# A change to a kernel

A Trainium2 kernel in Tile. Each change is traced through the code before it is run; then its result is given, and at the end why.

## The inputs

From the reference program:

~~~python
D_MODEL = 1024
BATCH = 1
SEQ = 512
DEPTH = 1
HEAD_DIM = 64
N_Q_HEADS = 8
N_KV_HEADS = 2
Q_GROUP = N_Q_HEADS // N_KV_HEADS
ATTN_WIDTH = N_Q_HEADS * HEAD_DIM
KV_WIDTH = N_KV_HEADS * HEAD_DIM
WINDOW = 128
ATTN_BLOCK = 128
ROPE_DIM = HEAD_DIM // 4
ROPE_THETA = 500000.0
N_G_HEADS = 8
G_HEAD_DIM = 64
GMLP_WIDTH = N_G_HEADS * G_HEAD_DIM
CHUNK = 128
MIX_WIDTH = ATTN_WIDTH + GMLP_WIDTH
IN_WIDTH = ATTN_WIDTH + 2 * KV_WIDTH + 2 * GMLP_WIDTH
SPLITS = (ATTN_WIDTH, ATTN_WIDTH + KV_WIDTH, ATTN_WIDTH + 2 * KV_WIDTH,
          ATTN_WIDTH + 2 * KV_WIDTH + GMLP_WIDTH)
N_EXPERTS = 32
TOP_K = 4
D_EXPERT = D_MODEL
SWIGLU_LIMIT = 7.0
SWIGLU_ALPHA = 1.702
EXPERT_BLOCK = 256
LN_EPS = 1e-5
DEEPNORM_ALPHA = (2.0 * DEPTH) ** 0.25
DEEPNORM_BETA = (8.0 * DEPTH) ** -0.25
kernel_name = "hybrid_swa_sink_gmlp_moe_deepnorm"
_first_inputs = setup_inputs
_narrow_inputs = setup_inputs
~~~

The reference program's inputs, by name, type and shape:

~~~text
x: float32 [1, 512, 1024]
positions: int32 [1, 512]
ln_in_g: float32 [1024]
ln_in_b: float32 [1024]
w_in: float32 [1, 1024, 1792]
b_in: float32 [1, 1792]
sinks: float32 [1, 8]
gn_g: float32 [1, 64]
gn_b: float32 [1, 64]
w_s: float32 [1, 8, 128, 128]
b_s: float32 [1, 8, 128]
w_out: float32 [1, 1024, 1024]
b_out: float32 [1, 1024]
ln1_g: float32 [1, 1024]
ln1_b: float32 [1, 1024]
w_router: float32 [1, 1024, 32]
b_router: float32 [1, 32]
w_gate_up: float32 [1, 32, 1024, 2048]
b_gate_up: float32 [1, 32, 2048]
w_down: float32 [1, 32, 1024, 1024]
b_down: float32 [1, 32, 1024]
ln2_g: float32 [1, 1024]
ln2_b: float32 [1, 1024]
~~~

## The kernel

This version passes the check below. Parts that the changes do not touch are left out, as marked.

~~~python
import math
from contextlib import ExitStack, contextmanager
import numpy as np
import concourse.bass as bass
import concourse.tile as tile
from concourse import mybir
from concourse._compat import with_exitstack
from concourse.masks import make_identity
F32 = mybir.dt.float32
F32R = mybir.dt.float32r
BF = mybir.dt.bfloat16
I32 = mybir.dt.int32
U32 = mybir.dt.uint32
U8 = mybir.dt.uint8
AF = mybir.ActivationFunctionType
OP = mybir.AluOpType
AX = mybir.AxisListType
PSUM = bass.MemoryType.PSUM
P = 128
D = 1024
S = 512
T = S // P
KT = D // P
HD = 64
NQ = 8
NKV = 2
E = 32
TOPK = 4
EPS = 1e-5
ALPHA = 2.0 ** 0.25
MAGIC = 12582912.0
NEG = -1e30
NRING_A = 3
NRING_B = 4
NSPLIT = 6
FM = 23
NPOOL = 6
LOOK = 4
INV_FREQ = [float(v) for v in np.float32(500000.0) ** (-np.arange(0, 16, 2, dtype=np.float32) / np.float32(16))]
def _bits(v, n):
    m, e = math.frexp(v)
    return math.ldexp(round(math.ldexp(m, n)), e - n)
# ... lines 43 to 52 left out
PIF = 3.1415925
PLAN = "L SS SS X SS SS X SS SS " + "L " * 13 + "SS SS"
@with_exitstack
def kernel_body(ctx: ExitStack, tc: tile.TileContext, x, pos, gb_in, w_in, b_in, sinks,
# ... lines 57 to 59 left out
    def rows(ap, n):
        return bass.AP(tensor=ap.tensor, offset=ap.offset, ap=[[0, P], [1, n]])
    const = ctx.enter_context(tc.tile_pool(name="const", bufs=1))
    ring = ctx.enter_context(tc.tile_pool(name="ring", bufs=NRING_A, reuse_waits="tile"))
    split = ctx.enter_context(tc.tile_pool(name="split", bufs=NSPLIT))
    dram = ctx.enter_context(tc.tile_pool(name="dram", bufs=1, space=bass.MemoryType.DRAM))
    h1d = dram.tile([S, D], F32, name="h1d")
    keep = ctx.enter_context(tc.tile_pool(name="keep", bufs=1))
    late = ExitStack()
    psp = ExitStack()
    ps = [psp.enter_context(tc.tile_pool(name="psp", bufs=1, space=PSUM))]
    def ps_pair(tag):
        return ps[0].tile([P, 2, 512], F32, name=tag)
    def ps_one():
        return ps[0].tile([P, 512], F32, name="accA", bufs=T)
    def ps_acc():
        return ps[0].tile([P, 2, 512], F32, name="acc", bufs=3)
    def ps_m():
        return ps[0].tile([P, 512], F32, name="misc", bufs=2)
    rings = [(ring, NRING_A)]
    turn = [0]
    def ring_tile(shape):
        if len(rings) == 1:
            return ring.tile(shape, F32, name="raw")
        i = turn[0]
        turn[0] = (i + 1) % (NRING_A + NRING_B)
        return rings[0 if i < NRING_A else 1][0].tile(shape, F32, name="raw")
    def load_w(src):
        raw = ring_tile([P, 4, 512])
        nc.sync.dma_start(out=raw, in_=src)
        return raw
    @contextmanager
    def in_order():
        traced = nc.cur_bb.bb.instructions
        n = len(traced)
        yield
        last = {}
        for i in traced[n:]:
            if i.engine in last:
                tc.add_manual_dep(i, last[i.engine].name, mybir.DependencyInfo(
                    mybir.DependencyClass.NoSync, mybir.DependencyReason.DATA), reason="in_order")
            last[i.engine] = i
    lo_turn = [0, 1 << 30, 3]
    def split_half(src, eng=None):
        hi = split.tile([P, 2, 512], F32R, name="hi")
        lo = split.tile([P, 2, 512], F32R, name="lo")
        nc.scalar.copy(out=hi, in_=src)
        lo_turn[0] += 1
        late_ = lo_turn[0] - lo_turn[1]
        eng = eng or nc.gpsimd if eng or 0 <= lo_turn[0] - FM < NPOOL or (lo_turn[0] % 5 in (1, 3) if late_ < 0 else late_ == lo_turn[2]) else nc.vector
        eng.tensor_sub(lo, src, hi)
        return hi, lo
    class Stream:
        def __init__(self):
            self.raw, self.parts, self.taken, self.done = [], {}, 0, 0
        def add(self, raw):
            self.raw.append(raw)
        def take(self, look=LOOK, eng=None):
            q = self.taken
            self.taken += 1
            while self.done <= q + look and self.done < 2 * len(self.raw):
                raw = self.raw[self.done // 2]
                self.parts[self.done] = split_half(raw[:, 2 * (self.done % 2):2 * (self.done % 2) + 2], eng)
                self.done += 1
            return self.parts.pop(q)
    stream = Stream()
    def neg_rsqrt(pool, dst, src, shape, scale, tag):
        w = pool.tile([P, 3] + shape, F32, name=tag, bufs=2)
        a, y, z = w[:, 0], w[:, 1], w[:, 2]
        vec = nc.vector
        vec.tensor_scalar(a, src, scale, EPS, op0=OP.mult, op1=OP.add)
# ... lines 131 to 140 left out
    def finish(pool, mv, n):
        rb = pool.tile([P, 2, n], F32, name="rb%d" % n, bufs=2)
        neg_rsqrt(pool, rb[:, 0], mv[:, :, 1], [n], 1.0, "nr%d" % n)
        nc.vector.tensor_mul(rb[:, 1], mv[:, :, 0], rb[:, 0])
        nc.vector.tensor_scalar(rb[:, 0], rb[:, 0], -1.0, None, op0=OP.mult)
        return rb[:, 0], rb[:, 1]
    ident = const.tile([P, P], F32)
    make_identity(nc, ident)
    hn = keep.tile([P, T, D], F32, name="hn")
    with ExitStack() as pc:
        def rpool(stack, name, bufs):
            return stack.enter_context(tc.tile_pool(name=name, bufs=bufs, side="right", reuse_waits="tile"))
# ... lines 153 to 160 left out
        gbt = pst.tile([16, P], F32, name="gbt")
        post = pst.tile([P, T], I32, name="post")
# ... lines 163 to 170 left out
        ones = pst.tile([P, P], F32, name="ones")
        nc.gpsimd.memset(ones, 1.0)
        mlow = pin.tile([P, P], F32, name="mlow")
        nc.gpsimd.affine_select(out=mlow, in_=ones, pattern=[[1, P]], compare_op=OP.is_ge, fill=0.0,
                                base=0, channel_multiplier=-1)
        mup = pin.tile([P, P], F32, name="mup")
        nc.gpsimd.affine_select(out=mup, in_=ones, pattern=[[-1, P]], compare_op=OP.is_gt, fill=0.0,
                                base=0, channel_multiplier=1)
        msel = pin.tile([P, P], U8, name="msel")
        tril = pin.tile([P, P], F32, name="tril")
# ... lines 181 to 183 left out
        inv = pst.tile([P, 8], F32, name="inv")
        for i in range(8):
            nc.gpsimd.memset(inv[:, i:i + 1], INV_FREQ[i])
        raw_kv = ring.tile([P, 4, 512], F32, name="raw")
# ... lines 188 to 190 left out
        bin_t = pin.tile([P, 768], F32, name="bin")
        nc.sync.dma_start(out=bin_t, in_=rows(b_in, 768))
        bg_raw = pst.tile([33, D], F32, name="bgr")
# ... lines 194 to 197 left out
        sink_t = pin.tile([P, NQ], F32, name="sink")
        bst = pin.tile([P, NQ], F32, name="bst")
        gng = pin.tile([P, HD], F32, name="gng")
        gnb = pin.tile([P, HD], F32, name="gnb")
        wst = pin.tile([P, NQ, P], F32, name="wst")
        for dst, src in ((sink_t, rows(sinks, NQ)), (bst, b_sT), (gng, rows(gn_g, HD)), (gnb, rows(gn_b, HD)), (wst, w_sT)):
# ... lines 204 to 206 left out
        bo = pin.tile([P, D], F32, name="bo")
# ... lines 208 to 215 left out
        for raw in raws:
# ... lines 217 to 219 left out
        gb = pst.tile([P, 2, KT], F32, name="gb")
        nc.vector.tensor_copy(gb.rearrange("p a k -> p (a k)"), gbp[:, 0:16])
        tT = pw.tile([P, 2, KT, S], F32R, name="tT")
        def split_T(src_p, k):
            nc.scalar.copy(out=tT[:, 0, k], in_=src_p)
            nc.vector.tensor_sub(tT[:, 1, k], src_p, tT[:, 0, k])
        def three(o, t, k, hi, lo, first, last):
            a = tT[:, 0, k, t * P:(t + 1) * P]
            b = tT[:, 1, k, t * P:(t + 1) * P]
            nc.tensor.matmul(o, lhsT=a, rhs=hi, start=first, stop=False)
            nc.tensor.matmul(o, lhsT=a, rhs=lo, start=False, stop=False)
            nc.tensor.matmul(o, lhsT=b, rhs=hi, start=False, stop=last)
        st = {}
        def bn(t, j):
            if t not in st:
                st[t] = wk.tile([P, 2, 6], F32, name="st%d" % t, bufs=1)
            nc.vector.bn_stats(st[t][:, j], hn[:, t, j * 512:(j + 1) * 512])
        def norm_in(ts):
            mv = wk.tile([P, len(ts), 2], F32, name="mv%d" % len(ts))
            for j, t in enumerate(ts):
                nc.vector.bn_aggr(mv[:, j], st[t])
            r, b = finish(wk, mv, len(ts))
            for j, t in enumerate(ts):
                nc.vector.tensor_scalar(hn[:, t], hn[:, t], r[:, j:j + 1], b[:, j:j + 1], op0=OP.mult, op1=OP.add)
        def turn_in(ts, q, eng):
# ... lines 245 to 248 left out
            hf = pst.tile([P, kn, n * P], F32, name="hf%d" % n, bufs=2)
# ... lines 250 to 266 left out
        def query(t, q):
            hi, lo = wq[q]
            for j in range(2):
                k = 2 * q + j
                three(accq[t], t, k, hi[:, j], lo[:, j], k == 0, k == KT - 1)
        def keyval(t, q):
            hi, lo = (w.rearrange("p a b -> p (a b)").rearrange("p (k n) -> p k n", n=256) for w in wkv[q])
            for j in range(4):
                k = 4 * q + j
                three(akv[:, t], t, k, hi[:, j], lo[:, j], k == 0, k == KT - 1)
        def rotary():
            posf = pst.tile([P, T], F32, name="posf")
            nc.gpsimd.tensor_copy(posf, post)
            ang = pst.tile([P, T, 8], F32, name="ang")
# ... lines 281 to 283 left out
            NA = T * 8
            trm = pst.tile([P, 3, NA], F32, name="trm")
            mq = pst.tile([P, 4, NA], F32, name="mq")
            v = nc.gpsimd
            pr = pst.tile([P, 3, NA], F32, name="pr")
            def mul_add(a, n, c):
                p = pr if len(a.shape) == 3 else pr[:, 0]
                v.tensor_scalar(p, n, c, None, op0=OP.mult)
                v.tensor_add(a, a, p)
            def rnd(dst, src, scale):
                v.tensor_scalar(dst, src, scale, MAGIC, op0=OP.mult, op1=OP.add)
                v.tensor_scalar(dst, dst, -MAGIC, None, op0=OP.add)
# ... lines 296 to 302 left out
            nred = pst.tile([P, 3, NA], F32, name="nred")
            def reduce(a, n):
                rnd(n, a, 1.0 / PI2)
                for cc in (C1, C2, C3):
                    mul_add(a, n, -cc)
# ... lines 308 to 318 left out
        with in_order():
# ... lines 320 to 330 left out
            query(0, 0)
            wq.append(stream.take(0, nc.gpsimd))
            wq.append(stream.take(0, nc.gpsimd))
            query(0, 1)
            lo = turn_in([1], 0, "v")
# ... lines 336 to 342 left out
            query(1, 0)
            wkv.append(stream.take(0, nc.vector))
            wkv.append(stream.take(0, nc.vector))
            angles = rotary()
            bn(3, 0)
# ... lines 348 to 355 left out
            sc = pin.tile([P, 2, T, 8], F32, name="sc")
# ... lines 357 to 362 left out
            bg = pin.tile([33, D], F32R, name="bg")
            nc.scalar.copy(out=bg, in_=bg_raw)
            nc.vector.tensor_sub(bg[32:33], bg_raw[32:33], bg[32:33])
            oner = pin.tile([33, P], F32R, name="oner")
            nc.scalar.copy(out=oner, in_=ones[0:33])
        p0.close()
        pa = pi.enter_context(ExitStack())
        att = rpool(pa, "att", 1)
        qk = pin.tile([P, T, 640], F32, name="qk")
        vt = pin.tile([P, T, 128], F32, name="vt")
        gu = pin.tile([P, T, 512], F32, name="gu")
        gv = pin.tile([P, T, 512], F32, name="gv")
        gvh = gv.rearrange("p t (h d) -> p t h d", d=HD)
        kT = att.tile([P, NKV, 2, S], F32R, name="kT")
        def rope(t0, c0, nh):
            ap = qk[:, t0:t0 + 2, c0:c0 + nh * HD].rearrange("p t (h d) -> p t h d", d=HD)
            sh = [P, 2, nh, 8]
            sb, cb = (sc[:, j, t0:t0 + 2, None, :].to_broadcast(sh) for j in range(2))
            r = pin.tile([P, 4] + sh[1:], F32, name="rp%d" % nh)
            a, b = ap[:, :, :, 0:8], ap[:, :, :, 8:16]
            nc.vector.tensor_mul(r[:, 0], a, cb)
            nc.vector.tensor_mul(r[:, 1], b, sb)
            nc.vector.tensor_mul(r[:, 2], b, cb)
            nc.vector.tensor_mul(r[:, 3], a, sb)
            nc.vector.tensor_sub(a, r[:, 0], r[:, 1])
            nc.vector.tensor_add(b, r[:, 2], r[:, 3])
        def bias_q(t):
            nc.vector.tensor_add(qk[:, t, 0:512], accq[t], bin_t[:, 0:512])
        def bias_kv(t):
            nc.vector.tensor_add(qk[:, t, 512:640], akv[:, t, 0:128], bin_t[:, 512:640])
            nc.vector.tensor_add(vt[:, t], akv[:, t, 128:256], bin_t[:, 640:768])
        def gating():
            for c, dst in ((512, gv), (0, gu)):
                acc = [ps_one() for _ in range(T)]
                for q in range(4):
                    hi, lo = stream.take()
                    for j in range(2):
                        k = q * 2 + j
                        for t in range(T):
                            if k == 0:
                                nc.tensor.matmul(acc[t], lhsT=oner, rhs=bg[:, c:c + 512], start=True, stop=False)
                            three(acc[t], t, k, hi[:, j], lo[:, j], False, k == KT - 1)
                            if k == KT - 1:
                                nc.scalar.activation(dst[:, t], acc[t], AF.Gelu)
                            yield
        fill = gating()
        def run(n):
            for _ in range(n):
                next(fill, None)
        H, hT_ = {}, {}
        def heads(n):
            kh = att.tile([P, NKV, 2, 2, HD], F32R, name="kh")
            kv = qk[:, n, 512:640].rearrange("p (g d) -> p g d", d=HD)
            for j in range(2):
                nc.scalar.copy(out=kh[:, :, 0, j], in_=kv)
                nc.vector.tensor_sub(kh[:, :, 1, j], kv, kh[:, :, 0, j])
            qh = att.tile([P, NQ, 2, HD], F32R, name="qh")
            qv = qk[:, n, 0:512].rearrange("p (h d) -> p h d", d=HD)
            nc.scalar.activation(qh[:, :, 0], qv, AF.Copy, scale=0.125)
            nc.vector.scalar_tensor_tensor(qh[:, :, 1], qv, 0.125, qh[:, :, 0], op0=OP.mult, op1=OP.subtract)
            H[n] = kh, qh
        def turn_k(n):
            khf = H[n][0].bitcast(F32)
            pt = ps_m()
            for g in range(NKV):
                for a in range(2):
                    i = g * 2 + a
                    nc.tensor.transpose(pt[:, i * P:(i + 1) * P], khf[:, g, a].rearrange("p a d -> p (a d)"), ident)
            nc.scalar.copy(out=kT[:, :, :, n * P:(n + 1) * P], in_=pt.rearrange("p (g a q) -> p g a q", g=2, a=2))
        def turn_q(n, g):
            qhf = H[n][1].bitcast(F32)
            pt = ps_m()
            for j in range(4):
                nc.tensor.transpose(pt[:, j * P:(j + 1) * P], qhf[:, g * 4 + j].rearrange("p a d -> p (a d)"), ident)
            qT = att.tile([P, 4, P], F32R, name="qT", bufs=2)
            nc.scalar.copy(out=qT, in_=pt.rearrange("p (h q) -> p h q", h=4))
            hT_[n, g] = qT
        A = {}
        def scores(n, g):
            sp = ps_pair("accD").rearrange("p a b -> p (a b)").rearrange("p (h j) -> p h j", j=256)
            k0, c0 = ((n - 1) * P, 0) if n else (0, P)
            for j in range(4):
                for a in range(2):
                    nc.tensor.matmul(sp[:, j, c0:256], lhsT=hT_[n, g][:, j], rhs=kT[:, g, a, k0:(n + 1) * P],
                                     start=a == 0, stop=a == 1)
            sb = att.tile([P, 4, P], F32, name="sb", bufs=2)
            if n:
                nc.scalar.copy(out=sb, in_=sp[:, :, 0:P])
            else:
                nc.gpsimd.memset(sb, NEG)
            A[n, g] = sp, sb
        def largest(n, g):
            sp, sb = A[n, g]
            nc.vector.copy_predicated(sb, msel[:, None, :].to_broadcast([P, 4, P]), sp[:, :, P:256])
            sm = att.tile([P, 5, 4], F32, name="sm", bufs=2)
            sk = sink_t[:, g * 4:g * 4 + 4]
            nc.vector.reduce_max(sm[:, 0], sb, axis=AX.X)
            nc.vector.tensor_tensor(sm[:, 0], sm[:, 0], sk, op=OP.max)
            nc.vector.tensor_scalar(sm[:, 1], sm[:, 0], -1.0, None, op0=OP.mult)
            nc.vector.tensor_add(sm[:, 2], sk, sm[:, 1])
            A[n, g] = sb, sm
        def exps(n, g):
            sb, sm = A[n, g]
            nc.scalar.activation(sm[:, 2], sm[:, 2], AF.Exp)
            for j in range(4):
                nc.scalar.activation(sb[:, j], sb[:, j], AF.Exp, bias=sm[:, 1, j:j + 1], scale=1.0,
                                     accum_out=sm[:, 3, j:j + 1])
        def turn_p(n, g):
            sb, sm = A[n, g]
            pt = ps_m()
            for j in range(4):
                nc.tensor.transpose(pt[:, j * P:(j + 1) * P], sb[:, j], ident)
            ptv = pt.rearrange("p (h q) -> p h q", h=4)
            pcur = att.tile([P, 4, P], F32, name="pcur", bufs=2)
            nc.vector.tensor_mul(pcur, ptv, mlow[:, None, :].to_broadcast([P, 4, P]))
            pprv = None
            if n:
                pprv = att.tile([P, 4, P], F32, name="pprv", bufs=2)
                nc.vector.tensor_mul(pprv, ptv, mup[:, None, :].to_broadcast([P, 4, P]))
            nc.vector.tensor_add(sm[:, 3], sm[:, 3], sm[:, 2])
            nc.vector.reciprocal(sm[:, 4], sm[:, 3])
            A[n, g] = pcur, pprv, sm
        def values(n, g):
            pcur, pprv, sm = A[n, g]
            po = ps_m()
            for j in range(4):
                if n:
                    nc.tensor.matmul(po[:, j * HD:(j + 1) * HD], lhsT=pprv[:, j],
                                     rhs=vt[:, n - 1, g * HD:(g + 1) * HD], start=True, stop=False)
                nc.tensor.matmul(po[:, j * HD:(j + 1) * HD], lhsT=pcur[:, j],
                                 rhs=vt[:, n, g * HD:(g + 1) * HD], start=not n, stop=True)
            A[n, g] = po, sm
        def weighted(n, g):
            po, sm = A.pop((n, g))
            nc.vector.tensor_tensor(qk[:, n, g * 256:(g + 1) * 256].rearrange("p (h d) -> p h d", d=HD),
                                    po[:, 0:256].rearrange("p (h d) -> p h d", d=HD),
                                    sm[:, 4, :, None].to_broadcast([P, 4, HD]), op=OP.mult)
        def gate_norm(t):
            gt = gvh[:, t:t + 2]
            gm = pin.tile([P, 2, 2, NQ], F32, name="gm")
            sq = pin.tile([P, 2, NQ, HD], F32, name="sq")
            nc.vector.reduce_sum(gm[:, 0], gt, axis=AX.X)
            nc.vector.tensor_scalar(gm[:, 0], gm[:, 0], 1.0 / HD, None, op0=OP.mult)
            nc.vector.tensor_tensor(gt, gt, gm[:, 0, :, :, None].to_broadcast([P, 2, NQ, HD]), op=OP.subtract)
            nc.scalar.activation(sq, gt, AF.Square)
            yield
            nc.vector.reduce_sum(gm[:, 1], sq, axis=AX.X)
            neg_rsqrt(pin, gm[:, 0], gm[:, 1], [2, NQ], 1.0 / HD, "nr8")
            nc.vector.scalar_tensor_tensor(gt, gt, -1.0, gm[:, 0, :, :, None].to_broadcast([P, 2, NQ, HD]),
                                           op0=OP.mult, op1=OP.mult)
            for j in range(2):
                nc.gpsimd.tensor_mul(gt[:, j], gt[:, j], gng[:, None, :].to_broadcast([P, NQ, HD]))
                nc.gpsimd.tensor_add(gt[:, j], gt[:, j], gnb[:, None, :].to_broadcast([P, NQ, HD]))
            yield
        def residual_in():
            nc.vector.tensor_scalar(gbb, gbb, ALPHA, None, op0=OP.mult)
            nc.gpsimd.tensor_add(gbb[:, 1], gbb[:, 1], bo)
            yield
            for t in range(T):
                nc.gpsimd.tensor_mul(hn[:, t], hn[:, t], gbb[:, 0])
                nc.gpsimd.tensor_add(hn[:, t], hn[:, t], gbb[:, 1])
                yield
        res = residual_in()
        gn = [gate_norm(0), gate_norm(2)]
        def slot(i):
            a, b = ((divmod(j, 2)) if 0 <= j < 2 * T else None for j in (i, i - 1))
            if b:
                turn_p(*b)
            if a:
                scores(*a)
            run(3)
            if a:
                largest(*a)
            if b:
                values(*b)
            if a:
                exps(*a)
            if b:
                weighted(*b)
            n = i // 2 + 1
            if n < T:
                if i % 2:
                    turn_k(n)
                    turn_q(n, 0)
                else:
                    heads(n)
            if a and not i % 2:
                turn_q(a[0], 1)
            run(5)
        with in_order():
            for t in (0, 1):
                bias_q(t)
# ... lines 555 to 571 left out
            for t in (2, 3):
                bias_kv(t)
            rope(2, 512, NKV)
            run(4)
            tri = nc.gpsimd.affine_select(out=wst, in_=wst, pattern=[[0, NQ], [1, P]], compare_op=OP.is_ge,
                                          fill=0.0, base=0, channel_multiplier=-1)
            for i in range(2 * T + 1):
                slot(i)
                if i >= 2:
                    next(res, None)
                if i >= 5:
                    next(gn[(i - 5) // 2], None)
            run(64)
            for g in range(2):
                pm = ps_pair("accD").rearrange("p a b -> p (a b)")
                for h in range(4 * g, 4 * g + 4):
                    pmv = pm[:, h % 4 * 256:h % 4 * 256 + 256].rearrange("p (t d) -> p t d", d=HD)
                    nc.tensor.matmul(pmv, lhsT=wst[:, h], rhs=gvh[:, :, h], start=True, stop=True)
                    gs = gu[:, :, h * HD:(h + 1) * HD]
                    nc.vector.scalar_tensor_tensor(gs, pmv, bst[:, h:h + 1], gs, op0=OP.add, op1=OP.mult)
            for _ in res:
                pass
        pa.close()
        for k in range(KT):
            pt = ps_m()
            for t in range(T):
                src = qk[:, t, k * P:(k + 1) * P] if k < 4 else gu[:, t, (k - 4) * P:(k - 3) * P]
                nc.tensor.transpose(pt[:, t * P:(t + 1) * P], src, ident)
            split_T(pt, k)
        pi.close()
        rt = ctx.enter_context(tc.tile_pool(name="rt", bufs=1, reuse_waits="tile"))
        ring_b = late.enter_context(tc.tile_pool(name="ringb", bufs=NRING_B, reuse_waits="tile"))
        rings.append((ring_b, NRING_B))
        wk2 = rpool(pc, "wk2", 2)
        l1 = [wk2.tile([P, D], F32, name="bc") for _ in range(2)]
# ... lines 607 to 609 left out
        wr = wk2.tile([P, KT, E], F32, name="wr", bufs=1)
        nc.sync.dma_start(out=wr, in_=w_router.rearrange("o (k p) e -> p (o k) e", p=P))
        brt = wk2.tile([P, E], F32, name="brt", bufs=1)
        nc.sync.dma_start(out=brt, in_=rows(b_router, E))
        wrh = wk2.tile([P, KT, 2, E], F32R, name="wrh", bufs=1)
        nc.scalar.copy(out=wrh[:, :, 0], in_=wr)
        nc.gpsimd.tensor_sub(wrh[:, :, 1], wr, wrh[:, :, 0])
        E2 = 2 * E
        def iota(tile_ap, n, base=0, cm=0):
            nc.gpsimd.iota(tile_ap, pattern=[[1, n]], base=base, channel_multiplier=cm,
                           allow_small_or_imprecise_dtypes=True)
        prow = rt.tile([P, 1], F32, name="prow")
        iota(prow, 1, cm=1)
        ie = rt.tile([P, E], F32, name="ie")
        iota(ie, E)
        slot1 = rt.tile([P, 2 * P], F32, name="slot1")
        nc.gpsimd.memset(slot1[:, 192:256], -1.0)
        iota(slot1[:, 0:192], 192, base=1)
        itok = rt.tile([P, S], F32, name="itok")
        iota(itok, S)
        oneb = rt.tile([P, P], BF, name="oneb")
        nc.gpsimd.memset(oneb, 1.0)
        before = rt.tile([P, P], BF, name="before")
        nc.gpsimd.affine_select(out=before, in_=oneb, pattern=[[1, P]], compare_op=OP.is_gt, fill=0.0,
                                base=0, channel_multiplier=-1)
        mhalf = rt.tile([P, 2, P], F32, name="mhalf")
        nc.gpsimd.memset(mhalf, 1.0)
        nc.gpsimd.memset(mhalf[:, 1, 64:P], 0.0)
        base = rt.tile([P, E], F32, name="base")
        nc.vector.tensor_scalar(base, ie, -1.0, float(E - 1), op0=OP.mult, op1=OP.add)
        nc.vector.memset(base[:, 0:1], 1.0e6)
        tmpc = rt.tile([P, 4], F32, name="tmpc")
# ... lines 642 to 648 left out
        zro = rt.tile([P, E], F32, name="zro")
        nc.gpsimd.memset(zro, 0.0)
        aux = rt.tile([P, T, E, 4], F32R, name="aux")
        aux0 = rt.tile([P, T, 4], F32R, name="aux0")
# ... lines 653 to 657 left out
        bt = rt.tile([P, D], F32R, name="bt")
        braw = wk2.tile([P, D], F32, name="braw", bufs=1)
        for j in range(4):
            nc.sync.dma_start(out=braw[j * E:(j + 1) * E], in_=b_gu[0, :, j // 2 * D:j // 2 * D + D])
        acc = [ps_one() for _ in range(T)]
        def first_half(t, k, hi, lo):
            three(acc[t], t, k, hi[:, k % 2], lo[:, k % 2], k == 0, k == KT - 1)
        for q in range(2):
            hi, lo = stream.take()
            for k in (2 * q, 2 * q + 1):
                for t in range(T):
                    first_half(t, k, hi, lo)
        sp2 = [stream.take(5 - q) for q in range(6)]
        G = keep.tile([P, T, E], F32, name="G")
        M2 = rt.tile([P, T, 4, E], BF, name="M2")
        for t in range(T):
            for k in range(4, KT):
                first_half(t, k, *sp2[(k - 4) // 2])
            o = ps_one() if t else ps_pair("accD")[:, 0]
            for k in range(KT):
                hi, lo = sp2[2 + k // 2]
                three(o, t, k, hi[:, k % 2], lo[:, k % 2], k == 0, k == KT - 1)
            q = wk2.tile([P, 4], F32, name="q1")
            for c, a in enumerate((acc[t], o)):
                h = hn[:, t, c * 512:(c + 1) * 512]
                nc.vector.scalar_tensor_tensor(h, a, 1.0, h, op0=OP.mult, op1=OP.add, accum_out=q[:, c:c + 1])
            nc.vector.tensor_scalar(q[:, 2:3], q[:, 0:1], q[:, 1:2], -1.0 / D, op0=OP.add, op1=OP.mult)
            junk = wk2.tile([P, D], BF, name="junk", bufs=1)
# ... lines 686 to 689 left out
            hT = wk2.tile([P, 2, KT, P], F32R, name="hT", bufs=1)
# ... lines 691 to 696 left out
            for c in range(2):
                pt = ps_m()
                for j in range(4):
                    k = c * 4 + j
                    nc.tensor.transpose(pt[:, j * P:(j + 1) * P], hn[:, t, k * P:(k + 1) * P], ident)
                pv = pt.rearrange("p (k q) -> p k q", k=4)
                ks = slice(c * 4, c * 4 + 4)
                nc.scalar.copy(out=hT[:, 0, ks], in_=pv)
                nc.vector.tensor_sub(hT[:, 1, ks], pv, hT[:, 0, ks])
                for k in range(c * 4, c * 4 + 4):
                    nc.tensor.matmul(pl[:, 0:2 * E], lhsT=hT[:, 0, k], rhs=wrh[:, k].rearrange("p a e -> p (a e)"),
                                     start=k == 0, stop=False)
                    nc.tensor.matmul(pl[:, 0:E], lhsT=hT[:, 1, k], rhs=wrh[:, k, 0], start=False, stop=k == KT - 1)
            lg = wk.tile([P, E], F32, name="lg")
            nc.vector.tensor_add(lg, pl[:, 0:E], brt)
            nc.vector.tensor_add(lg, lg, pl[:, E:2 * E])
            m8 = wk.tile([P, 8], F32, name="m8")
            i8 = wk.tile([P, 8], U32, name="i8")
            tk = wk.tile([P, 4, 4], F32, name="tk")
# ... lines 716 to 721 left out
            eq = wk.tile([P, 4, E], F32, name="eq")
# ... lines 723 to 729 left out
            if t == 1:
                nc.scalar.copy(out=bt, in_=braw)
                for j in (1, 3):
                    nc.gpsimd.tensor_sub(bt[j * E:(j + 1) * E], braw[j * E:(j + 1) * E], bt[j * E:(j + 1) * E])
    psp.close()
    ps[0] = ctx.enter_context(tc.tile_pool(name="ps", bufs=1, space=PSUM, reuse_waits="tile"))
    moe = late.enter_context(tc.tile_pool(name="moe", bufs=1, reuse_waits="tile"))
    mw = late.enter_context(tc.tile_pool(name="mw", bufs=2, reuse_waits="tile"))
# ... lines 738 to 741 left out
    steps = []
    for i, w in enumerate(words):
        if i == 0:
            steps.append((0, "L", 0))
# ... lines 746 to 752 left out
    for r, w, _ in steps:
        cap[r] = {"X": 192, "L": 128, "S": 64}[w]
    pp = ps_m()
    for t in range(T):
        o = pp[:, t * E:(t + 1) * E]
        nc.tensor.matmul(o, lhsT=before, rhs=M2[:, t, 0], start=True, stop=t == 0)
        for u in range(t):
            nc.tensor.matmul(o, lhsT=oneb, rhs=M2[:, u, 0], start=False, stop=u == t - 1)
    tab = moe.tile([P, 3, T, E], F32R, name="tab")
# ... lines 762 to 767 left out
    vpos = moe.tile([P, T, E], F32, name="vpos")
    perm = moe.tile([P, E], F32, name="perm")
    permr = moe.tile([E, E], F32R, name="permr")
    order = keep.tile([1, E], I32, name="order")
    over = keep.tile([1, E + 1], I32, name="over")
    god = dram.tile([P, T, E], F32, name="god")
    def routing():
# ... lines 775 to 782 left out
        cc = moe.tile([P, 2], F32, name="cc")
        nc.vector.tensor_copy(cc[:, 0:1], pc_[:, 0:1])
        nc.vector.scalar_tensor_tensor(cc[:, 1:2], cc[:, 0:1], float(E), tmpc[:, 2:3], op0=OP.mult, op1=OP.add)
        rowk = moe.tile([P, E], F32, name="rowk")
# ... lines 787 to 794 left out
    def tables():
        trt = mw.tile([E, 3, S], F32R, name="y")
# ... lines 797 to 807 left out
        pv = pg[:, 0:3 * T * E].rearrange("p (j t e) -> p j t e", j=3, t=T)
# ... lines 809 to 812 left out
        capr = mw.tile([P, E], F32, name="capr", bufs=1)
# ... lines 814 to 817 left out
        gover = mw.tile([P, T, E], F32, name="sh", bufs=1)
        nc.vector.tensor_tensor(gover, vpos, capr[:, None, :].to_broadcast([P, T, E]), op=OP.is_gt)
        ovs = mw.tile([P, E], F32, name="capr2", bufs=1)
# ... lines 821 to 824 left out
        ovt = mw.tile([1, 1], F32, name="ovt", bufs=1)
        nc.vector.reduce_sum(ovt, pg[0:1, 0:E], axis=AX.X)
        nc.vector.tensor_copy(over[:, E:E + 1], ovt)
        gsum = mw.tile([P, T, E], F32, name="oh", bufs=1)
# ... lines 829 to 832 left out
    def residual():
        wdn = mw.tile([3 * E, S], F32R, name="sh", bufs=1)
        braw = mw.tile([3 * E, D], F32, name="sg")
        for j in range(3):
            nc.gpsimd.dma_start(out=braw[j * E:(j + 1) * E], in_=b_dn[0])
        bdn = mw.tile([3 * E, D], F32R, name="y")
        nc.scalar.copy(out=bdn, in_=braw)
        nc.vector.tensor_sub(bdn[E:E2], braw[E:E2], bdn[E:E2])
        gl = mw.tile([P, T, 3, E], F32, name="oh", bufs=1)
# ... lines 842 to 858 left out
    def expert(i):
        r = steps[i][0]
        if i == 0:
            return 0
        if r not in regs:
            regs[r] = nc.sync.value_load(order[0:1, r:r + 1], min_val=0, max_val=E - 1)
        return regs[r]
    def fetch(i, j):
        e = expert(i)
        raw = ring_tile([P, 4, 512])
        sel = e if i == 0 else bass.ds(e, 1)
        if j < 8:
            c, k = divmod(j, 4)
            src = guv[0, e, k, :, :, c] if i == 0 else guv[0, sel, k, :, :, c].rearrange("o p q g j -> p (o q) g j")
            nc.sync.dma_start(out=raw.rearrange("p (q g) j -> p q g j", g=2), in_=src)
        else:
            src = dnv[0, e, j - 8] if i == 0 else dnv[0, sel, j - 8].rearrange("o p n -> p (o n)")
            nc.sync.dma_start(out=raw.rearrange("p a b -> p (a b)"), in_=src)
        stream.add(raw)
    def fetch_cols(i, c):
        raw = ring_tile([P, 4, 512])
        for j in range(2):
            src = dnv[0, bass.ds(expert(i), 1), 2 + j].rearrange("o p (q d) -> p (o q) d", q=2)
            nc.sync.dma_start(out=raw[:, 2 * j:2 * j + 2], in_=src[:, :, c * 512:(c + 1) * 512])
        stream.add(raw)
    XT, XG, SL, YH = {}, {}, {}, {}
    def prep(u):
        r, off, pair = u
        first = u == (0, 0, False)
        oh = mw.tile([P, T, P], F32R, name="oh", bufs=1)
# ... lines 889 to 901 left out
        sl = mw.tile([P, 4], F32, name="sl", bufs=5)
        idx = mw.tile([P, 1], I32, name="idx", bufs=2)
# ... lines 904 to 909 left out
        xg = mw.tile([P, D], F32, name="xg", bufs=1)
# ... lines 911 to 914 left out
    def prep_t(u):
        pair = u[2]
        xg = XG.pop(u)
        xT = mw.tile([P, KT, 2, P], F32R, name="xT")
        XT[u] = xT
        for c in range(2):
            pt = ps_m()
            for j in range(4):
                k = c * 4 + j
                nc.tensor.transpose(pt[:, j * P:(j + 1) * P], pick(xg, k), ident)
            split_pair(xT, c, pt, pair)
            yield
    def pick(ap, k):
        a = (k // 2) * 2 * P + k % 2
        return ap[:, a:a + 2 * P - 1:2]
    def split_pair(dst, c, pt, pair):
        ks = slice(c * 4, c * 4 + 4)
        if pair:
            pv = pt.rearrange("p (k m s) -> p k m s", k=4, m=2)
            dv = dst[:, ks].rearrange("p k m (a s) -> p k m a s", a=2)
            nc.scalar.copy(out=dv[:, :, :, 0], in_=pv)
            nc.vector.tensor_sub(dv[:, :, :, 1], pv, dv[:, :, :, 0])
        else:
            pv = pt.rearrange("p (k s) -> p k s", k=4)
            nc.scalar.copy(out=dst[:, ks, 0], in_=pv)
            nc.vector.tensor_sub(dst[:, ks, 1], pv, dst[:, ks, 0])
    def scatter(u):
        sh = mw.tile([P, S], F32R, name="sh", bufs=1)
# ... lines 943 to 955 left out
    def pump():
        clock[0] += 1
        for ent in side:
            if ent[1] <= clock[0]:
                try:
                    ent[1] = clock[0] + (next(ent[0]) or 0)
                except StopIteration:
                    side.remove(ent)
                    return pump()
                return
    def drain(g):
        for _ in g:
            pass
    def drain_all():
        while side:
            drain(side.pop(0)[0])
    def chain(gs):
        for g in gs:
            yield from g
    def units(i):
        r, w, m = steps[i]
        if w == "X":
            return [(r, 0, False), (r, P, True)]
        if w == "L":
            return [(r, 0, False)]
        return [(r - m, 0, True)]
    def mms(outs, src, pair, hs, ls, first, last):
        for o, h, l in zip(outs, hs, ls):
            st = src[0]
            nc.tensor.matmul(o, lhsT=st, rhs=h, start=first, stop=False)
            nc.tensor.matmul(o, lhsT=st, rhs=l, start=False, stop=last and pair)
        if not pair:
            for o, h in zip(outs, hs):
                nc.tensor.matmul(o, lhsT=src[1], rhs=h, start=False, stop=last)
    first = prep((0, 0, False))
# ... lines 991 to 995 left out
    NS = len(steps)
# ... lines 997 to 1005 left out
    def fetch_next():
        if todo:
            i, j = todo.pop(0)
            if i < NS - 1 or j < 10:
                fetch(i, j)
            else:
                fetch_cols(i, j - 10)
    for _ in range(12):
        fetch_next()
    state = {}
    def begin(i):
        r, w, m = steps[i]
        us = units(i)
        sels = {}
        for pair in sorted({u[2] for u in us}):
            sels[pair] = mw.tile([P, P], F32R, name="sel%d" % pair, bufs=1)
            nc.vector.tensor_scalar(sels[pair], mhalf[:, int(pair)], perm[:, r:r + 1], None, op0=OP.mult)
        state[i] = dict(us=us, sels=sels, pend=[], hT={}, dn=None)
# ... lines 1024 to 1026 left out
    def load_group(u):
        n = groups.index(u)
        if u not in XG:
            yield from prep(u)
            yield 6
        yield from prep_t(u)
        if n + 1 < len(groups):
            yield from prep(groups[n + 1])
# ... lines 1035 to 1037 left out
        w, (_, w1, m1) = steps[i][1], steps[i + 1]
# ... lines 1039 to 1048 left out
    def swiglu(i, accs, c):
        r, w, m = steps[i]
        st = state[i]
        for u, acc in zip(st["us"], accs):
            pair = u[2]
            n_ = 64 if pair else P
            g = mw.tile([P, 2, 512], F32, name="sg")
# ... lines 1056 to 1065 left out
            def tr(u=u, g=g, pair=pair, n_=n_):
                pt = ps_m()
                for j in range(4):
                    nc.tensor.transpose(pt[:, j * n_:(j + 1) * n_], pick(g[0:n_, 1], j), ident[0:n_, 0:n_])
                pv = pt[:, 0:4 * n_].rearrange("p (k s) -> p k s", k=4)
                d = [mw.tile([P, 4, P], F32R, name="hT%d" % c, bufs=3) for _ in range(1 if pair else 2)]
                st["hT"][u, c] = d
                hi, lo = (d[0][:, :, 0:64], d[0][:, :, 64:128]) if pair else d
                nc.scalar.copy(out=hi, in_=pv)
                nc.vector.tensor_sub(lo, pv, hi)
# ... lines 1076 to 1084 left out
        waiting = st if c else state.get(i - 1, {"pend": []})
# ... lines 1086 to 1120 left out
    def settle(left=0):
        while len(scat) > left:
            ent = scat.pop(0)
            if ent in side:
                side.remove(ent)
                drain(ent[0])
    def output(i, u, a, y, c, end=False):
        m = steps[i][2]
        h = slice(0, P)
        if u[2]:
            h, o = slice(m * 64, m * 64 + 64), slice(64 - m * 64, 128 - m * 64)
            if end:
                ys = mw.tile([P, 1, 512], F32, name="sg")
            else:
                ys = mw.tile([P, 1, 512], F32, name="ys", bufs=1)
# ... lines 1136 to 1141 left out
    def y_tile(i, u):
        if steps[i][1:] != ("S", 1):
            settle(1)
            YH[u] = mw.tile([P, 2, 2, 512], F32R, name="y")
        return YH[u]
    def outputs(i):
        for u, a in zip(state[i]["us"], state[i]["dn"]):
            y = y_tile(i, u)
            for c in (slice(0, 1), slice(1, 2)) if u[2] else (slice(0, 2),):
                output(i, u, a[:, c], y, c)
            if steps[i][1:] != ("S", 0):
                scat.append([scatter(u), 0])
                side.append(scat[-1])
        state.pop(i - 1, None)
    ov = out.rearrange("o (t p) d -> p (o t) d", p=P)
    def norm_params():
        gb2 = ring.tile([P, 4, 512], F32, name="raw").rearrange("p a b -> p (a b)").rearrange("p (a d) -> p a d", d=D)
        nc.sync.dma_start(out=gb2[:, 0], in_=rows(ln2_g, D))
        nc.sync.dma_start(out=gb2[:, 1], in_=rows(ln2_b, D))
        nc.gpsimd.tensor_scalar(gb2[:, 0], gb2[:, 0], -1.0, None, op0=OP.mult)
        return gb2
    def norm_out(sums, gb2):
        q = rt.tile([P, 2, T], F32, name="q2")
        zs = [ring.tile([P, 4, 512], F32, name="raw") for _ in range(2)]
# ... lines 1166 to 1171 left out
        for ts in ((0, 1), (2, 3)):
# ... lines 1173 to 1187 left out
    def ending():
# ... lines 1189 to 1195 left out
        sh = mw.tile([P, S], F32R, name="sh", bufs=1)
        nc.vector.tensor_scalar(sh, itok, SL[u][:, 0:1], None, op0=OP.is_equal)
        acc, y = st["dn"], y_tile(i, u)
        n = 64 if u[2] and u[1] else P
        sums = rt.tile([P, T, 2], F32, name="sum2")
        def place(t, c):
            pt = ps_m()
            for j in range(2):
                nc.tensor.matmul(pt, lhsT=sh[0:n, t * P:(t + 1) * P], rhs=y[0:n, j, c], start=j == 0, stop=j == 1)
            h = hn[:, t, c * 512:(c + 1) * 512]
            nc.vector.scalar_tensor_tensor(h, pt, 1.0, h, op0=OP.mult, op1=OP.add, accum_out=sums[:, t, c:c + 1])
# ... lines 1207 to 1241 left out
    some = nc.values_load(over[0:1, E:E + 1], min_val=0, max_val=S * TOPK)
    with tc.If(some > 0), ExitStack() as po:
        ob = po.enter_context(tc.tile_pool(name="ob", bufs=1))
        ow = po.enter_context(tc.tile_pool(name="ow", bufs=2))
        xa = ob.tile([P, 2, KT, S], F32R, name="xa")
        ha = ob.tile([P, 2, KT, S], F32R, name="ha")
        for t in range(T):
            xt = ow.tile([P, D], F32, name="xt")
# ... lines 1250 to 1257 left out
        with tc.For_i(0, E, 1) as rv:
            more = nc.values_load(over[0:1, bass.ds(rv, 1)], min_val=0, max_val=S)
            with tc.If(more > 0):
                ev = nc.sync.value_load(order[0:1, bass.ds(rv, 1)], min_val=0, max_val=E - 1)
                gcol = ow.tile([P, T], F32, name="gcol")
                nc.sync.dma_start(out=gcol, in_=god[:, :, bass.ds(rv, 1)].rearrange("p t o -> p (t o)"))
                def dense(src, c, k, raw_src, accs):
                    raw = ow.tile([P, 512], F32, name="raw2")
                    nc.sync.dma_start(out=raw.rearrange("p (g j) -> p g j", j=raw_src.shape[-1]), in_=raw_src)
                    hi = ow.tile([P, 512], F32R, name="hi2")
                    lo = ow.tile([P, 512], F32R, name="lo2")
# ... lines 1269 to 1276 left out
                for c in range(4):
                    br = ow.tile([P, 2, 256], F32, name="br")
# ... lines 1279 to 1283 left out
                    for t in range(T):
                        g = ow.tile([P, 2, 256], F32, name="g2")
# ... lines 1286 to 1305 left out
        sums = ob.tile([P, T, 2], F32, name="sums")
        nc.vector.reduce_sum(sums, hn.rearrange("p t (c d) -> p t c d", c=2), axis=AX.X)
        norm_out(sums, norm_params())
_OUT = (1, 512, 1024)
def _layout(i):
    i = {k: np.asarray(v) for k, v in i.items()}
    a = {
        "x": i["x"], "pos": i["positions"].reshape(T, P).T,
        "gb_in": np.concatenate([i["ln_in_g"].reshape(KT, P), i["ln_in_b"].reshape(KT, P)]),
        "w_in": i["w_in"], "b_in": i["b_in"], "sinks": i["sinks"], "gn_g": i["gn_g"], "gn_b": i["gn_b"],
        "w_sT": i["w_s"][0].transpose(2, 0, 1), "b_sT": i["b_s"][0].T,
        "w_out": i["w_out"], "b_out": i["b_out"], "ln1_g": i["ln1_g"], "ln1_b": i["ln1_b"],
        "w_router": i["w_router"], "b_router": i["b_router"], "w_gu": i["w_gate_up"], "b_gu": i["b_gate_up"],
        "w_dn": i["w_down"], "b_dn": i["b_down"], "ln2_g": i["ln2_g"], "ln2_b": i["ln2_b"],
    }
    return {k: np.ascontiguousarray(v) for k, v in a.items()}
def kernel(**inputs):
# ... lines 1323 to 1326 left out
    for name, a in _layout(inputs).items():
        arrays[f"in_{name}_dram"] = a
        args.append(nc.dram_tensor(f"in_{name}_dram", a.shape, mybir.dt.from_np(a.dtype), kind="ExternalInput").ap())
    args.append(nc.dram_tensor("out_0_dram", _OUT, F32, kind="ExternalOutput").ap())
# ... lines 1331 to 1335 left out
~~~

## The check

Each version is built for the chip and then run in the instruction-level simulator with its race detector on. The run must end, and the outputs must be finite and agree with the reference within bounds. A version can fail by a data race, a semaphore race, a deadlock, NaN or inf, wrong values, a read of memory that it has not written, or a refusal by the build. The simulator fills memory that was never written with NaN and refuses most reads of bytes that still belong to an earlier tile. Tile gives a tile its slot at its first write; tiles of one tag take their slots in the order in which the code first writes them, while other ready work may be reordered; a deadlock over slots is found when the kernel is built.

## Change 1, to the kernel above

~~~diff
--- before.py
+++ after.py
@@ -35,6 +35,9 @@
 NSPLIT = 6
 FM = 23
 NPOOL = 6
+PRE = 2
+F1 = 3
+F2 = 6
 LOOK = 4
 INV_FREQ = [float(v) for v in np.float32(500000.0) ** (-np.arange(0, 16, 2, dtype=np.float32) / np.float32(16))]
 def _bits(v, n):
@@ -405,6 +408,37 @@
                             if k == KT - 1:
                                 nc.scalar.activation(dst[:, t], acc[t], AF.Gelu)
                             yield
+            acc = [ps_one() for _ in range(T)]
+            parts = [stream.take(3 - q) for q in range(2)]
+            first.extend((acc, parts))
+            for t in range(3):
+                turn_out(t, 0)
+                yield
+            for g in range(2):
+                pm = ps_pair("accD").rearrange("p a b -> p (a b)")
+                for h in range(4 * g, 4 * g + 4):
+                    pmv = pm[:, h % 4 * 256:h % 4 * 256 + 256].rearrange("p (t d) -> p t d", d=HD)
+                    nc.tensor.matmul(pmv, lhsT=wst[:, h], rhs=gvh[:, :, h], start=True, stop=True)
+                    gs = gu[:, :, h * HD:(h + 1) * HD]
+                    nc.vector.scalar_tensor_tensor(gs, pmv, bst[:, h:h + 1], gs, op0=OP.add, op1=OP.mult)
+                    yield
+            for t in range(3):
+                for k in range(4):
+                    out_half(t, k)
+                    yield
+        first = []
+        def turn_out(t, k0):
+            src = gu if k0 else qk
+            pt = ps_m()
+            for k in range(4):
+                nc.tensor.transpose(pt[:, k * P:(k + 1) * P], src[:, t, k * P:(k + 1) * P], ident)
+            pv = pt.rearrange("p (k q) -> p k q", k=4)
+            ks, ts = slice(k0, k0 + 4), slice(t * P, (t + 1) * P)
+            nc.scalar.copy(out=tT[:, 0, ks, ts], in_=pv)
+            nc.vector.tensor_sub(tT[:, 1, ks, ts], pv, tT[:, 0, ks, ts])
+        def out_half(t, k, parts=None):
+            hi, lo = (parts or first[1])[k % 4 // 2]
+            three(first[0][t], t, k, hi[:, k % 2], lo[:, k % 2], k == 0, k == KT - 1)
         fill = gating()
         def run(n):
             for _ in range(n):
@@ -530,7 +564,7 @@
                 turn_p(*b)
             if a:
                 scores(*a)
-            run(3)
+            run(F1)
             if a:
                 largest(*a)
             if b:
@@ -548,7 +582,7 @@
                     heads(n)
             if a and not i % 2:
                 turn_q(a[0], 1)
-            run(5)
+            run(F2)
         with in_order():
             for t in (0, 1):
                 bias_q(t)
@@ -572,32 +606,26 @@
             for t in (2, 3):
                 bias_kv(t)
             rope(2, 512, NKV)
-            run(4)
+            run(PRE)
             tri = nc.gpsimd.affine_select(out=wst, in_=wst, pattern=[[0, NQ], [1, P]], compare_op=OP.is_ge,
                                           fill=0.0, base=0, channel_multiplier=-1)
             for i in range(2 * T + 1):
                 slot(i)
-                if i >= 2:
+                if i < 3:
                     next(res, None)
-                if i >= 5:
-                    next(gn[(i - 5) // 2], None)
+                elif i < 7:
+                    next(gn[(i - 3) // 2], None)
+                else:
+                    next(res, None)
+            turn_out(3, 0)
             run(64)
-            for g in range(2):
-                pm = ps_pair("accD").rearrange("p a b -> p (a b)")
-                for h in range(4 * g, 4 * g + 4):
-                    pmv = pm[:, h % 4 * 256:h % 4 * 256 + 256].rearrange("p (t d) -> p t d", d=HD)
-                    nc.tensor.matmul(pmv, lhsT=wst[:, h], rhs=gvh[:, :, h], start=True, stop=True)
-                    gs = gu[:, :, h * HD:(h + 1) * HD]
-                    nc.vector.scalar_tensor_tensor(gs, pmv, bst[:, h:h + 1], gs, op0=OP.add, op1=OP.mult)
+            for k in range(4):
+                out_half(3, k)
+            for t in range(T):
+                turn_out(t, 4)
             for _ in res:
                 pass
         pa.close()
-        for k in range(KT):
-            pt = ps_m()
-            for t in range(T):
-                src = qk[:, t, k * P:(k + 1) * P] if k < 4 else gu[:, t, (k - 4) * P:(k - 3) * P]
-                nc.tensor.transpose(pt[:, t * P:(t + 1) * P], src, ident)
-            split_T(pt, k)
         pi.close()
         rt = ctx.enter_context(tc.tile_pool(name="rt", bufs=1, reuse_waits="tile"))
         ring_b = late.enter_context(tc.tile_pool(name="ringb", bufs=NRING_B, reuse_waits="tile"))
@@ -659,26 +687,18 @@
         braw = wk2.tile([P, D], F32, name="braw", bufs=1)
         for j in range(4):
             nc.sync.dma_start(out=braw[j * E:(j + 1) * E], in_=b_gu[0, :, j // 2 * D:j // 2 * D + D])
-        acc = [ps_one() for _ in range(T)]
-        def first_half(t, k, hi, lo):
-            three(acc[t], t, k, hi[:, k % 2], lo[:, k % 2], k == 0, k == KT - 1)
-        for q in range(2):
-            hi, lo = stream.take()
-            for k in (2 * q, 2 * q + 1):
-                for t in range(T):
-                    first_half(t, k, hi, lo)
         sp2 = [stream.take(5 - q) for q in range(6)]
         G = keep.tile([P, T, E], F32, name="G")
         M2 = rt.tile([P, T, 4, E], BF, name="M2")
         for t in range(T):
             for k in range(4, KT):
-                first_half(t, k, *sp2[(k - 4) // 2])
+                out_half(t, k, sp2)
             o = ps_one() if t else ps_pair("accD")[:, 0]
             for k in range(KT):
                 hi, lo = sp2[2 + k // 2]
                 three(o, t, k, hi[:, k % 2], lo[:, k % 2], k == 0, k == KT - 1)
             q = wk2.tile([P, 4], F32, name="q1")
-            for c, a in enumerate((acc[t], o)):
+            for c, a in enumerate((first[0][t], o)):
                 h = hn[:, t, c * 512:(c + 1) * 512]
                 nc.vector.scalar_tensor_tensor(h, a, 1.0, h, op0=OP.mult, op1=OP.add, accum_out=q[:, c:c + 1])
             nc.vector.tensor_scalar(q[:, 2:3], q[:, 0:1], q[:, 1:2], -1.0 / D, op0=OP.add, op1=OP.mult)
~~~

### Trace

1. The diff in order.
   - It adds constants PRE=2, F1=3, F2=6.
   - `gating()` gains a tail: four `accA` banks, two `stream.take` calls, three `turn_out`, eight spatial-gate units on PSUM tag `accD`, and twelve `out_half`.
   - It adds `first`, `turn_out` (tag `misc`, writes `tT`) and `out_half` (PE into `first[0][t]`).
   - `slot` uses run(F1)/run(F2), that is 3/6 instead of 3/5, and run(4) becomes run(PRE).
   - The calls of `res` and `gn` move to other slots. The spatial block leaves the end of the section, and `turn_out(3, 0)`, `out_half(3, k)` and `turn_out(t, 4)` are added.
   - The transposes of all k after `pa.close()` go away.
   - `first_half` and its takes are replaced by `out_half(t, k, sp2)` and `first[0][t]`.

2. Names. `first` is a kernel_body variable, rebound later by `first = prep((0, 0, False))`. The last `out_half` call is in the router loop, before that line. `three` and `prep` have their own `first`. Inside `gating`, `acc` and `parts` are local. Nothing reads a wrong binding.

3. Index check of `out_half`. For k=0..3, `(first[1])[k % 4 // 2]` gives parts 0,0,1,1. For k=4..7 with `sp2` it gives sp2[0], sp2[0], sp2[1], sp2[1], equal to the old `(k - 4) // 2`. start is at k==0 and stop at k==7, each t in its own bank of `accA`. The values agree with the old code.

4. Split slots. Let the first gating half be g. Eight takes with look 4 split up to half g+11. The new takes g+8 (look 3) and g+9 (look 2) both stop at g+11, so nothing new is split. Halves g+8..g+11 fit in 6 slots. The `sp2` takes then split g+12..g+15; g+14 and g+15 need the slots of g+8 and g+9, whose last readers `out_half(3, k)` are earlier in the code. Whether the w_out raws are already in the stream is in left-out lines; the prefetch of the old gating would want them, but this is not shown.

5. `tT` reuse. `turn_out(0, 0)` overwrites `tT[:, :, 0:4, 0:128]`, which gating reads as its input. Gating has 2·4·2·4 = 64 yields, so `turn_out(0, 0)` is the 65th unit, after every gating read in code order. Tile tracks the write-after-read. The direct `turn_out(3, 0)` comes after 2+81 = 83 units, also past 64. Closed.

6. Unit numbers. Units 1–32 produce gv, 33–64 produce gu, 65–67 are `turn_out(0..2, 0)`, 68–71 are spatial h=0..3 on the first `pm`, 72–75 are h=4..7 on the second, and 76–87 are `out_half`. Let X be the units run in left-out lines 555–571, X ≥ 0. Before slot i, X+2+9i units have run: X+2 at i=0, X+38 at i=4, X+65 at i=7.

7. gate_norm. gn[0] runs after slots 3 and 4. After slot 3 there are X+38 ≥ 32 units, so gv exists. gn[1] runs after slots 5 and 6. The `res` generator has 5 yields and gets i=0,1,2,7,8: five calls. These counts fit. With X ≤ 2, unit 68 comes after the last gn step.

8. qk for `turn_out(2, 0)`, unit 67. `weighted(2, 1)` is in slot 6 between run(3) and run(6). With X=0, unit 67 is in slot 7, after it. Closed for X=0.

9. `misc` (bufs=2). `turn_out` takes one tile and releases it within its own unit. Across run(F1) no `misc` tile is held, since `turn_p` has emitted its readers and `values` comes later. Across run(F2), `weighted` has been emitted. No cycle here.

10. `accD`, question: can a spatial unit fall while another `accD` tile is live? `ps_pair` takes bufs=1 from its pool, and 4+2+2 banks fill the 8. In `slot` the order is
    `scores(*a)` → `run(F1)` → `largest(*a)`.
    `scores` writes `sp = ps_pair("accD")`, and the last reader of `sp` is `nc.vector.copy_predicated(sb, msel..., sp[:, :, P:256])` in `largest`. So `sp` is live over the whole run(F1).

11. Trips by hand with X=0.
    - Slot 0: two units done, run(3) makes units 3–5; all are gating units on `accA`. Harmless.
    - Slot 4: 38 done, run(3) makes 39–41. Harmless.
    - Slot 7, a=(3, 1): 65 done. `scores(3, 1)` writes `sp`. run(3) makes units 66, 67, 68. Unit 68 calls `ps_pair("accD")`, emits `nc.tensor.matmul(pmv, lhsT=wst[:, h], ...)`, and then on Vector `scalar_tensor_tensor(gs, pmv, ...)`. Only afterwards is `largest(3, 1)` emitted.

12. Dependencies of that trip. The `pm` matmul is the first write of the next `accD` tile, so it needs the only slot, which `sp` releases after `copy_predicated`. The Vector `scalar_tensor_tensor` needs the `pm` matmul. `in_order()` chains every instruction of one engine in traced order, so `copy_predicated` stands behind that `scalar_tensor_tensor` on Vector. The ring is: matmul waits for `copy_predicated`, that waits for `scalar_tensor_tensor`, and that waits for the matmul. The scheduler may not reorder Vector here, because of the manual edges. Nothing breaks the ring.

13. Could the hidden X remove it? The eight units 68–75 have to avoid every run(3) of slots 0–7, and a `pm` may not be half done when the next `scores` is issued: its remaining matmuls would stand behind `scores` on PE while `scores` waits for its release.
    - X=0..2: unit 68 lies in run(3) of slot 7.
    - X=3: unit 68 is in slot 6's run(6), 69–71 come after `scores(3, 1)` on PE, a ring again.
    - X=6: 68–71 fit in slot 6, but unit 72 falls into slot 7's run(3).
    - X=10: slot 6's run(3) makes 67–69 with `sp` live.

    A run(6) window holds at most six units and there are eight, so every X below about 73 meets a ring. An X that large would have run all 75 units before slot 0, ahead of the gate norm and of the attention output. No plausible X helps.

14. The old code had the spatial block after all slots and `run(64)`, when no `sp` was live. The move into the generator is what brings the two `accD` users together.

15. Weighing. The indices, `tT`, `misc` and the split slots close. The stream contents at the new takes rest on left-out lines. The slot cycle on `accD` is certain under the in-order edges and is met when the schedule is built, before any value is computed. A possible too-early spatial unit (X ≥ 3) would give wrong values, but the same case also stops on `accD`. The forecast is a deadlock over the single `accD` slot in slot 7.

Verdict before the run: it deadlocks (chance of passing: 4 in 100).

### Result

The version deadlocked.

~~~text
DeadlockException: Deadlock detected!
Tile hi_1628 (needed by I-1630, InstTensorCopy from kernel.py::109) is waiting for a slot of tag 'hi' (without tag= or offset=, a tile's tag is its name) of pool 'split' (bufs=6); all of that tag's slots are held by hi_1011, hi_1071, hi_1177, hi_1267, hi_1620, hi_1624.
Tile accD_1394 (needed by I-1395, InstMatmult from kernel.py::421) is waiting for a slot of tag 'accD' (without tag= or offset=, a tile's tag is its name) of pool 'psp' (bufs=1); all of that tag's slots are held by accD_1369.
Tile raw_2173 (needed by I-2174, InstDMACopy from kernel.py::893) is waiting for a slot of tag 'raw' (without tag= or offset=, a tile's tag is its name) of pool 'ring' (bufs=3); all of that tag's slots are held by raw_159, raw_2169, raw_2171.
If the tiles on a line above must be live at the same time, raise bufs= for their tag or give some of them another tag.
  line 1351, in kernel: with tile.TileContext(nc) as tc:
~~~

## Trying a fix

Steps 10 to 12 found this ring: accD_1369 is the `sp` of `scores(3, 1)`, and accD_1394 with I-1395 is unit 68's `pm` and its matmul. The repair must keep spatial units off `accD`; a `misc` tile per head is freed inside its unit.

~~~diff
--- before.py
+++ after.py
@@ -416,7 +416,6 @@
                 yield
             for g in range(2):
-                pm = ps_pair("accD").rearrange("p a b -> p (a b)")
                 for h in range(4 * g, 4 * g + 4):
-                    pmv = pm[:, h % 4 * 256:h % 4 * 256 + 256].rearrange("p (t d) -> p t d", d=HD)
+                    pmv = ps_m()[:, 0:256].rearrange("p (t d) -> p t d", d=HD)
                     nc.tensor.matmul(pmv, lhsT=wst[:, h], rhs=gvh[:, :, h], start=True, stop=True)
                     gs = gu[:, :, h * HD:(h + 1) * HD]
~~~

Each spatial unit now emits its matmul and its only reader before its yield, so both `misc` slots are always released by earlier instructions. No bank is added. The 14 numbers before accD_1394 match two `turn_out` units, which supports slot 7, after both gate norms. The `hi` and `raw` waits should vanish with the ring. Left-out stream code and timing around the early residual remain the risks, and they look small. Chance of passing: 88 in 100.

The patched version passed the check.

The run confirms that the ring is gone and the values agree; the patched version was not run on a chip. The patch cures the fault and adds no manual edge. Keeping the spatial units off `accD` was not the only repair: they can use it where no `sp` is live and each `pm` is read before the next `scores`, as in the original kernel. It gives up the four-head `accD` tile: spatial units now share the two `misc` slots with attention. "Supports slot 7" is weak: 14 numbers fit X=9 in slot 6 equally. Slot 7 needs X=0, whose lines are left out; the spacing of the `hi` tiles, counted below, supports it.

## Why change 1 failed

With `bufs=1`, a tile that waits for a slot needs the last reader of the tile before it, so under a fixed engine order that reader must not stand behind work that needs the new tile. The rule comes from the code: `bufs=1` for `accD` and the manual edges of `in_order()`. In the original kernel the spatial block ran after every slot and `run(64)`, when no `sp` was live. The `hi` and `raw` lines were likely work stalled behind the ring.

On a chip. The build stops while the instructions are being ordered, so no program exists and nothing reaches a chip.

The trace in hindsight. Steps 10 to 12 decided it, and they hold.

Steps 6, 7, 8, 11 and 13 rested on X from left-out lines. The ids agree with X=0: from `hi_1011` to `hi_1071` there are 60, which is 32 for units 33 to 40 with their split and 28 for the first `gn` step, `turn_p` and `scores` between slots 3 and 4. X=9 would leave 24 in place of 28.

The same numbers answer step 4's doubt about the stream at the new takes. `hi_1011`, `hi_1071`, `hi_1177` and `hi_1267` fit splits at units 33, 41, 49 and 57, so halves g+8 to g+11 were already split before unit 65. The patched version's pass speaks for their contents.

The early read of `gvh` in step 15, conditional on X of 3 or more, does not arise at X=0: unit 68 comes in slot 7, after the last `gn` step. The patched version keeps that place and passes with right values.

To carry over. When work is moved into a generator that is pumped between other calls under fixed per-engine order, list the tiles that are live across each pump point. Where they hold all slots of a tag, check that no pumped unit needs a new tile of that tag and puts work that waits for it ahead of the last reader of the tile whose slot it needs, or ahead of work which that reader needs. Check the other way too: a pumped unit's own tile that stays live across a pump point must not hold up the code around it.
